# A change to a kernel

A Trainium2 kernel in raw Bass. Each change is traced through the code before it is run; then its result is given, and at the end why.

## The inputs

From the reference program:

~~~python
D_MODEL = 1024
BATCH = 1
SEQ = 512
DEPTH = 1
DEC_BATCH = 8
DEC_SEQ = 4
PAST_LEN = 256
PAGE_SIZE = 128
HEAD_DIM = 64
NSA_HEADS = D_MODEL // 128
NSA_KV_HEADS = 2
DSA_HEADS = D_MODEL // 128
DSA_KV_HEADS = 2
N_NSA_KV = 6
CMP_BLOCK = 32
CMP_STRIDE = 16
CMP_HIDDEN = 2 * HEAD_DIM
SEL_BLOCK = 64
N_SEL = 16
WINDOW = 512
IDX_HEADS = 4
IDX_DIM = 64
DSA_TOPK_MAX = 256
ROPE_THETA = 10000.0
Q_BLOCK = 128
EPS = 1e-6
NEG = -1e30
FORCED_SCORE = 1e4
IN_WIDTHS = (
    NSA_HEADS * HEAD_DIM,
    N_NSA_KV * NSA_KV_HEADS * HEAD_DIM,
    NSA_HEADS * 3,
    NSA_HEADS * HEAD_DIM,
    DSA_HEADS * HEAD_DIM,
    2 * DSA_KV_HEADS * HEAD_DIM,
    IDX_HEADS * IDX_DIM,
    IDX_DIM,
    IDX_HEADS,
    DSA_HEADS * HEAD_DIM,
    2 * D_MODEL,
)
IN_TOTAL = sum(IN_WIDTHS)
kernel_name = 'nsa_dsa_gated_hybrid_step'
_drawn_inputs = setup_inputs
def setup_inputs(seed: int = 0) -> dict:
    key = jax.random.key(seed)
    ks = jax.random.split(key, 20)
    f32 = jnp.float32
    n_pages = PAST_LEN // PAGE_SIZE
    n_used = DEC_BATCH * n_pages
    n_pool = n_used + (n_used + 3) // 4
    wb = min(WINDOW, PAST_LEN)
    width = NSA_HEADS * HEAD_DIM
    def nrm(k, shape, s=1.0):
        return jax.random.normal(k, shape, f32) * s
    page_table = jax.random.permutation(ks[0], n_pool)[:n_used].reshape(DEC_BATCH, n_pages).astype(jnp.int32)
    return {
        'x_prompt': nrm(ks[1], (BATCH, SEQ, D_MODEL)),
        'x_sample': nrm(ks[2], (DEC_BATCH, DEC_SEQ, D_MODEL)),
        'cache_nsa_kv': nrm(ks[3], (DEPTH, n_pool, PAGE_SIZE, 4, NSA_KV_HEADS, HEAD_DIM)),
        'cache_dsa_kv': nrm(ks[4], (DEPTH, n_pool, PAGE_SIZE, 2, DSA_KV_HEADS, HEAD_DIM)),
        'cache_dsa_idx_k': nrm(ks[5], (DEPTH, n_pool, PAGE_SIZE, IDX_DIM)),
        'state_nsa_win_kv': nrm(ks[6], (DEPTH, DEC_BATCH, wb, 2, NSA_KV_HEADS, HEAD_DIM)),
        'page_table': page_table,
        'c_prompt': nrm(ks[7], (BATCH, D_MODEL)),
        'c_sample': nrm(ks[8], (DEC_BATCH, D_MODEL)),
        'norm_g': 1.0 + nrm(ks[9], (DEPTH, D_MODEL), 0.02),
        'w_ada': nrm(ks[10], (DEPTH, D_MODEL, 3 * D_MODEL), 0.5 * D_MODEL ** -0.5),
        'b_ada': nrm(ks[11], (DEPTH, 3 * D_MODEL), 0.01),
        'w_in': nrm(ks[12], (DEPTH, D_MODEL, IN_TOTAL), D_MODEL ** -0.5),
        'cmp_pe': nrm(ks[13], (DEPTH, 2, CMP_BLOCK, HEAD_DIM), 0.1),
        'cmp_w1': nrm(ks[14], (DEPTH, 2, CMP_BLOCK * HEAD_DIM, CMP_HIDDEN), (CMP_BLOCK * HEAD_DIM) ** -0.5),
        'cmp_w2': nrm(ks[15], (DEPTH, 2, CMP_HIDDEN, HEAD_DIM), CMP_HIDDEN ** -0.5),
        'w_up_nsa': nrm(ks[16], (DEPTH, width, D_MODEL), width ** -0.5),
        'w_up_dsa': nrm(ks[17], (DEPTH, DSA_HEADS * HEAD_DIM, D_MODEL), (DSA_HEADS * HEAD_DIM) ** -0.5),
        'w_out': nrm(ks[18], (DEPTH, D_MODEL, D_MODEL), D_MODEL ** -0.5),
        'final_g': 1.0 + nrm(ks[19], (D_MODEL,), 0.02),
    }
def setup_inputs(seed=0):
    import zlib
    import numpy as np
    out = dict(_drawn_inputs(seed))
    spreads = {}
    factors = {'cache_nsa_kv': 4.409,
     'cache_dsa_kv': 2.688,
     'cache_dsa_idx_k': 3.016,
     'norm_g': 2.921,
     'b_ada': 4.218,
     'cmp_pe': 8.0,
     'cmp_w1': 3.86,
     'cmp_w2': 3.099,
     'final_g': 2.84}
    for name, (base, spread) in spreads.items():
        noise = np.random.default_rng([zlib.crc32(name.encode()), seed]).standard_normal(out[name].shape)
        drawn = base * np.exp(spread * noise) if base else spread * noise
        out[name] = jnp.asarray(drawn.astype(out[name].dtype))
    for name, factor in factors.items():
        out[name] = (out[name] * factor).astype(out[name].dtype)
    return out
~~~

## The kernel

This version passes the check below. Parts that the changes do not touch are left out, as marked.

~~~python
import math
from contextlib import ExitStack
import concourse.bass as bass
from concourse import mybir
F32 = mybir.dt.float32
F32R = mybir.dt.float32r
I32 = mybir.dt.int32
ALU = mybir.AluOpType
ACT = mybir.ActivationFunctionType
AX = mybir.AxisListType
P = 128
D = 1024
KT = D // P
SEQ = 512
NSEQ, NEW = 8, 4
NS = NSEQ * NEW
TOK = SEQ + NS
# ... lines 18 to 20 left out
NT = 5
# ... lines 22 to 46 left out
JOBS = [("T", i) for i in range(6)] + G_JOBS
G_EVAC = {"z": "a", "mn": "a", "md": "a", "un": "v", "ud": "v", "y": "v"}
PIECES = [2 if k in ("un", "ud") else 4 for k, _ in JOBS]
FIRST = [sum(PIECES[:i]) for i in range(len(JOBS) + 1)]
def _plan_aux():
    aux = []
    def add(at, kind, n, e):
# ... lines 54 to 118 left out
FIRST_OF = {w: min(i for i, u in enumerate(UNITS) if REAL[i] and owner(u) == w) for w in LAST_OF}
SAMPLE_OWNERS = [w for w in range(len(OWNERS)) if OWNERS[w][0] in "ND"]
KV_ORDER = [(u[1], u[2]) for u in UNITS if u[0] == "K"]
def kv_slot(b, T):
    return KV_ORDER.index((b, T)) % 2
LOADS = []
# ... lines 125 to 132 stand in the diff
        LOADS.extend([("w", job, 0), *extra, ("w", job, 1)])
    LOADS.append(("w", 6, 0))
    LOADS.extend(("kv", b, T) for b, T in KV_ORDER)
    LOADS.append(("w", 6, 1))
    for job in range(7, len(JOBS)):
        weights(job)
# ... lines 139 to 153 stand in the diff
N_DMAS = {"w": 1, "ada": 1, "cmpw": 1, "kv": 8}
def dmas_of(key):
    if key[0] == "w" and JOBS[key[1]][0] in ("un", "ud", "z"):
# ... lines 157 to 215 left out
def spread(ap, at, n):
    dims = [list(d) for d in ap.ap]
    return bass.AP(ap.tensor, ap.offset, dims[:at] + [[0, n]] + dims[at:])
def build(nc, a, o):
    ctx = ExitStack()
    with ctx:
        def sb(name, shape, dt=F32, st=ctx):
            return st.enter_context(nc.sbuf_tensor(name, shape, dt))
        def sem(name):
            return ctx.enter_context(nc.semaphore(name))
        tab = sb("tab", [P, NTAB])
        def tb(name, rows=P):
            return tab[0:rows, TAB[name][0]:TAB[name][1]]
        ident = tb("ident")
        hT = [sb(f"hT_{n}", [P, KT, TOK], F32R) for n in ("hi", "lo")]
# ... lines 231 to 240 left out
        gT = sb("norm_gT", [P, KT])
# ... lines 242 to 245 left out
        abc = ExitStack()
        qT = [sb(f"qT_{n}", [P, 4, SEQ], F32, abc) for n in ("plain", "rot", "dsa")]
        qTi = sb("qT_idx", [P, 2, SEQ], F32, abc)
        cached = sb("cached", [P, 2048], F32, abc)
        kT = [None, sb("kT_slc", [P, SEQ], F32, abc), cached[:, 0:SEQ], cached[:, SEQ:2 * SEQ]]
        kzi = sb("kz_idx", [P, 2, SEQ], F32, abc)
        knew = [None] + [sb(f"k_new_{n}", [P, NS], F32, abc) for n in ("slc", "win", "dsa")]
        kni = sb("k_new_idx", [HD, NS], F32, abc)
        ckT = sb("ckT", [P, 32], F32, abc)
# ... lines 255 to 261 stand in the diff
        selS = sb("sel_sample", [P, 2, NKS], F32, abc)
        ab = ExitStack()
        stg = sb("staging", [P, 3, NT * 512], F32, ab)
# ... lines 265 to 272 left out
        AB = sb("mod_AB", [P, 2, KT, 9], F32, ab)
# ... lines 274 to 294 left out
        yb = sb("y", [P, NT, D], F32, d)
        fgb = sb("final_g", [P, D], F32, d)
        gateP = sb("gate_prompt", [P, D], F32, d)
        xs = stg[:, :, :].rearrange("p a n -> p (a n)")[:, 0:NT * D].rearrange("p (t n) -> p t n", t=NT)
        mod = stg[:, 2, 0:2048]
# ... lines 300 to 305 stand in the diff
        ikTs = rTs[0:HD]
        iqz = qT[DSAQ][0:HD, 0:2, :].rearrange("p j n -> p (j n)")
        iqa = qT[DSAQ][0:HD, 2, 0:P]
        gateS = sg2[:, :, :].rearrange("p a n -> p (a n)")[:, 0:2 * P]
        gate_p = zs[:, :, :].rearrange("p a n -> p (a n)")[:, 0:D].rearrange("p (k n) -> p k n", k=KT)
        mod_part = relu_d[:, 0, :]
        psum = ctx.enter_context(nc.psum_tensor("psum", [P, 8, 512], F32))
        bank = [psum[:, i, :] for i in range(8)]
# ... lines 314 to 320 stand in the diff
        act_step, dve_step, pool_step = sem("act_step"), sem("dve_step"), sem("pool_step")
        zeroed = sem("zeroed")
        csilu, c_turned, cT_made = sem("csilu"), sem("c_turned"), sem("cT_made")
        small_made = sem("small_made")
# ... lines 325 to 331 stand in the diff
        score_added = sem("score_added")
        sdots_weighted, sel_made = sem("sdots_weighted"), sem("sel_made")
        stored = {n: sem(f"stored_{n}") for n in ("idx", "kv", "dkv", "win", "old", "y")}
        s_done, masked, exped = sem("scores_done"), sem("masked"), sem("exped")
        r_made, scaled = sem("r_made"), sem("scaled")
        pt_done, pt_copied = sem("pt_done"), sem("pt_copied")
        pv_done, o_copied = sem("pv_done"), sem("o_copied")
        oS_laid, oS_turned = sem("oS_laid"), sem("oS_turned")
        g_done, g_act, g_dve = sem("g_done"), sem("g_act"), sem("g_dve")
        z_mul, oz_hi, oz_lo = sem("z_mul"), sem("oz_hi"), sem("oz_lo")
        m_made, mT_hi, mT_lo = sem("m_made"), sem("mT_hi"), sem("mT_lo")
        in_fg, in_xy = sem("in_fg"), sem("in_xy")
        gate_spread, gate_done, gate_made = sem("gate_spread"), sem("gate_done"), sem("gate_made")
        y_sum, y_sq, y_ms, y_root, y_rec = sem("y_sum"), sem("y_sq"), sem("y_ms"), sem("y_root"), sem("y_rec")
        y_scaled, y_left, y_right = sem("y_scaled"), sem("y_left"), sem("y_right")
        LAST = len(JOBS) - 1
        def arrived(eng, key):
            i = LOAD_AT[key]
            eng.wait_ge(loaded[slot(i)], 16 * sum(dmas_of(LOADS[k]) for k in range(i + 1) if slot(k) == slot(i)))
# ... lines 351 to 380 left out
        G0 = 6
        POOL_SPLITS = FIRST[G0]
        GA, GV = [0], [0]
        for kind, _ in G_JOBS:
# ... lines 385 to 394 left out
        def tile_ready(eng, job, t):
# ... lines 396 to 398 left out
            elif g >= 0 and G_JOBS[g][0] != "y":
                each = blocks_of(job)
                if t % each == each - 1:
                    eng.wait_ge(piece_used, FIRST[job] + t // each + 1)
                else:
                    eng.wait_ge(g_done, g_signals(g) + t // 2 + 1)
            elif t == 4:
                eng.wait_ge(q_done, 2 * SAMPLED.index(job) + 2)
            elif t == 3:
                eng.wait_ge(piece_used, FIRST[job + 1])
            elif g < 0:
                eng.wait_ge(t_done, 3 * job + t + 1)
# ... lines 411 to 419 left out
        def piece(n):
            job = max(j for j in range(len(JOBS)) if FIRST[j] <= n)
            q = n - FIRST[job]
            w = T_JOBS[JOBS[job][1]][1] if JOBS[job][0] == "T" else 512
            return ("w", job, q // 2), q % 2, w
        def w_part(which, n, w):
            if n >= FIRST[LAST]:
                at = 1024 * (n - FIRST[LAST])
                return hT[which][:, :, :].rearrange("p k n -> p (k n)")[:, at:at + 1024]
            return whl[which][n % 2][:, :, :].rearrange("p k n -> p (k n)")[:, 0:2 * w]
        def split_views(n, which):
            key, half, w = piece(n)
# ... lines 432 to 442 left out
        def h_flat(i, k):
            return rope_b[:, i % 2, :] if k < KT else hS[:, :, :]
        def by_group(x):
            return x.rearrange("p (g j d) -> p g j d", g=2, j=4)
        def by_pair(x):
            return x.rearrange("p (j g d) -> p g j d", g=2, j=4)
# ... lines 449 to 454 stand in the diff
        def moves(kind, n, src, copy):
            if kind == "qi":
                return copy(qTi[:, n, 0:SEQ], src[:, :])
# ... lines 458 to 497 left out
        def _(sp):
            sp.dma_start(c_raw[0:1, :], a["c_prompt"]).then_inc(in_c, 16)
            sp.dma_start(c_raw[1:9, :], a["c_sample"]).then_inc(in_c, 16)
            sp.dma_start(tab[:, 0:TAB_A], a["tables"][:, 0:TAB_A]).then_inc(in_tab, 16)
            sp.dma_start(ng8, a["norm_g"].rearrange("l (k p) -> (l k) p", p=P)).then_inc(in_small, 16)
            sp.dma_start(pe32, a["cmp_pe"][0].rearrange("s (i r) d -> (s i) (r d)", r=2)).then_inc(in_small, 16)
            sp.dma_start(bada[:, :], a["b_ada"].rearrange("l (c n) -> (l c) n", c=6)).then_inc(in_small, 16)
            sp.dma_start(pages[:, :], a["page_table"].rearrange("s n -> (s n)").rearrange("(a n) -> a n", a=1)).then_inc(in_pages, 16)
# ... lines 506 to 508 left out
            def cached_rows(step):
                if step == 0:
                    sp.wait_ge(in_pages, 16)
                else:
                    sp.wait_ge(aux_done, AUX_AT[("ikT", 3) if step == 1 else ("raw", (0, 3))] + 1)
# ... lines 514 to 524 left out
            for i, key in enumerate(LOADS):
# ... lines 526 to 529 left out
                if kind == "w" and x == LAST:
                    sp.wait_ge(piece_used, FIRST[LAST - 1])
                elif former is not None:
                    old = LOADS[former]
                    if old[0] == "w":
                        sp.wait_ge(lo_made, FIRST[old[1]] + 2 * old[2] + 2)
                        if old[1] in SAMPLED:
                            sp.wait_ge(q_done, 2 * SAMPLED.index(old[1]) + old[2] + 1)
                    elif old[0] == "kv":
                        sp.wait_ge(pv_done, ORD[UNITS.index(("S", *old[1:]))] + 1)
                    elif old[0] == "cmpw":
                        sp.wait_ge(aux_done, AUX_AT[("hid", old[1])] + 1)
# ... lines 542 to 550 stand in the diff
                    job, c = JOBS[x]
                    if job in ("un", "ud"):
                        w = a["w_up_nsa" if job == "un" else "w_up_dsa"][0]
                        for g in range(2):
                            sp.dma_start(st[64 * g:64 * g + 64, :].rearrange("p (j n) -> p j n", j=4),
                                         w[256 * g:256 * g + 256, 512 * c:512 * c + 512]
                                         .rearrange("(j d) n -> d j n", j=4)).then_inc(loaded[s], 16)
# ... lines 558 to 566 left out
                    if job == "z":
                        v = st[:, :].rearrange("p (k g n) -> p k g n", k=KT, g=2)
                        for g in range(2):
                            lo = at + 256 * g + P * e
                            sp.dma_start(v[:, :, g, :], w[:, lo:lo + P].rearrange("(k p) n -> p k n", p=P))\
                                .then_inc(loaded[s], 16)
                    elif job in ("mn", "md"):
                        sp.dma_start(st[:, :].rearrange("p (k n) -> p k n", k=KT),
                                     w[:, at + 256 * e:at + 256 * e + 256].rearrange("(k p) n -> p k n", p=P))\
                            .then_inc(loaded[s], 16)
                    else:
                        sp.dma_start(st[:, 0:4 * n].rearrange("p (k n) -> p k n", k=4),
                                     w[512 * e:512 * e + 512, at:at + n].rearrange("(k p) n -> p k n", p=P))\
                            .then_inc(loaded[s], 16)
                elif kind == "ada":
                    sp.dma_start(st[:, :].rearrange("p (k n) -> p k n", k=4),
                                 a["w_ada"][0][512 * e:512 * e + 512, 512 * x:512 * x + 512]
                                 .rearrange("(k p) n -> p k n", p=P)).then_inc(loaded[s], 16)
                elif kind == "cmpw":
                    sp.dma_start(st[:, :].rearrange("p (i n) -> p i n", i=16),
                                 a["cmp_w1"][0][x].rearrange("(i p) n -> p i n", p=P)).then_inc(loaded[s], 16)
                else:
                    v = st[:, :].rearrange("p (n c) -> p n c", n=8)
                    if x == WIN:
                        sp.dma_start(v, a["state_nsa_win_kv"][0, 4 * e:4 * e + 4]
                                     .rearrange("s (h p) x g d -> p (s h) (x g d)", p=PAGE)).then_inc(loaded[s], 16)
                        continue
                    for n in range(8):
                        pg = bass.ds(page(8 * e + n), 1)
                        src = a["cache_nsa_kv"][0, pg, :, 2:4] if x == SLC else a["cache_dsa_kv"][0, pg]
                        sp.dma_start(v[:, n, :], src.rearrange("a p x g d -> (a p) (x g d)")).then_inc(loaded[s], 16)
            for t in TILES:
                dst = o["y_s"].rearrange("s t n -> (s t) n") if t == 4 else o["y_p"][0, P * t:P * t + P]
                sp.wait_ge(y_left, place(t) + 1)
                sp.dma_start(dst[:, 0:512], yb[0:rows(t), t, 0:512]).then_inc(stored["y"], 16)
                sp.wait_ge(y_right, place(t) + 1)
                sp.dma_start(dst[:, 512:1024], yb[0:rows(t), t, 512:1024]).then_inc(stored["y"], 16)
            for name in ("idx", "kv", "dkv", "win"):
                sp.wait_ge(stored[name], 32)
            sp.wait_ge(stored["old"], 16)
            sp.wait_ge(stored["y"], 32 * NT)
        @block.gpsimd
        def _(pool):
# ... lines 610 to 620 left out
            def split_lo(n):
                pool.wait_ge(hi_made, n + 1)
                arrived(pool, piece(n)[0])
                if n >= 2:
                    pool.wait_ge(piece_used, n - 1)
# ... lines 626 to 633 stand in the diff
                                   a["state_nsa_win_kv"][0, :, NEW:PAST].rearrange("s w x g d -> s (w x g d)"))\
                        .then_inc(stored["old"], 16)
                for n in before_evac(job):
                    if n < POOL_SPLITS:
                        split_lo(n)
                c0, H = ROPED[job]
                for t in TILES:
# ... lines 641 to 647 left out
                    pool.tensor_tensor(dst, dst, rb, ALU.add).then_inc(roped, 1)
# ... lines 649 to 651 left out
                pool.wait_ge(roped, NT * (job + 1))
# ... lines 653 to 686 left out
            for t in TILES:
                pool.wait_ge(y_sq, place(t) + 1)
                y = yb[0:rows(t), t, 0:512]
                pool.tensor_tensor(y, y, fgb[0:rows(t), 0:512], ALU.mult).then_inc(y_scaled, 1)
        @block.tensor
        def _(pe):
            mm = pe.matmul
            def three(out, left, right, first, last, **kw):
                mm(out, left[0], right[0], start=first, stop=False, skip_group_check=True)
                mm(out, left[1], right[0], start=False, stop=False, skip_group_check=True)
                return mm(out, left[0], right[1], start=False, stop=last, skip_group_check=True)
# ... lines 698 to 704 left out
            pe.transpose(bank[6][:, 8:40], pe32, ident[0:32, 0:32]).then_inc(c_turned, 1)
            def modulation(c, e, out, alone):
                if e == 0:
                    mm(out[0:32, :], tb("brow", 6)[:, 32 * c:32 * c + 32], bada[:, :], start=True, stop=False,
                       skip_group_check=True)
                arrived(pe, ("ada", c, e))
                w = staged(("ada", c, e))[:, :].rearrange("p (k n) -> p k n", k=4)
                for k in range(4):
                    last = mm(out[32 * k:32 * k + 32, :], cT[:, 4 * e + k, :], w[:, k, :],
                              start=(k > 0 if e == 0 else alone), stop=(alone or e == 1), skip_group_check=True)
                return last
            def turn_x(k):
                for t in range(4):
                    last = pe.transpose(bank[k][:, P * t:P * t + P], xs[:, t, P * k:P * k + P], ident)
# ... lines 719 to 749 stand in the diff
                if JOBS[job] == ("y", 0):
                    left = mS
                    pe.wait_ge(mT_lo, 4 * e + 4)
                    if not e:
                        g_read(pe, job - G0 - 1, 2)
                        g_read(pe, job - G0 - 2, 2)
                elif JOBS[job] == ("y", 1):
                    left = mS
                    if not e:
                        g_read(pe, job - G0 - 1, place(4))
# ... lines 760 to 766 stand in the diff
                    right = staged(("w", job, e))[:, w * (k % 4):w * (k % 4) + w]
                    for q, at, cols in sample_parts(job, right):
                        n = math.prod(cols.shape[1:])
                        out = bank[4][NS * q:NS * q + NS, at:at + n]
                        last = mm(out if len(cols.shape) == 2 else out.rearrange("p (g d) -> p g d", g=2),
                                  left[:, k, :], cols, start=(k == 0 and at == 0), stop=(k == KT - 1), skip_group_check=True)
                last.then_inc(q_done, 1)
            def token_major(job, left):
                for n in range(FIRST[job], FIRST[job + 1]):
# ... lines 776 to 783 stand in the diff
                    for e in range(2):
# ... lines 785 to 794 stand in the diff
                        for i in range(2):
                            k = 2 * q + i
                            last = three(bank[t][:, 0:w], [x[:, k, P * t:P * t + P] for x in left],
                                         [w_part(x, n, w)[:, i * w:i * w + w] for x in range(2)],
                                         q == 0 and i == 0, final and i == 1)
# ... lines 800 to 809 stand in the diff
            def last_job(left):
                job, w = LAST, 512
                samples(job, 0)
                samples(job, 1)
                for t in range(4):
                    g_read(pe, job - G0 - 1, place(t))
                    for q in range(4):
                        n = FIRST[job] + q
                        if t == 0:
                            pe.wait_ge(lo_made, n + 1)
# ... lines 820 to 837 left out
            def feature_major(job):
# ... lines 839 to 842 left out
                for n in range(FIRST[job], FIRST[job + 1]):
                    pe.wait_ge(lo_made, n + 1)
# ... lines 845 to 865 left out
                    last.then_inc(piece_used, 1)
# ... lines 867 to 872 left out
            def aux(slot):
                for i, (at, kind, n, _) in enumerate(AUX):
# ... lines 875 to 882 left out
                    elif kind == "modT":
                        aux_wait(pe, "mod", n)
# ... lines 885 to 887 left out
                    elif kind == "qi":
                        pe.wait_ge(roped, NT * (J_IDX + 1))
# ... lines 890 to 898 left out
                    elif kind in ("k", "kn"):
                        job, c0 = {SLC: (J_KV, 256), DSA: (J_DKV, 0), WIN: (J_WIN, 0)}[n]
                        pe.wait_ge(roped, NT * (job + 1))
# ... lines 902 to 927 left out
                    elif kind in ("q", "qs"):
# ... lines 929 to 932 left out
                        else:
                            pe.wait_ge(roped, NT * (job + 1))
# ... lines 935 to 978 left out
                    elif kind == "selx":
                        pe.wait_ge(sel_made, 1)
                        last = mm(out[:, 0:NKS], tb("expand", NS)[:, P * n:P * n + P], scoreS[:, :], start=True,
                                  stop=True)
                    elif kind == "grow":
                        pe.wait_ge(t_act, act_tiles(J_WIN, 3))
# ... lines 985 to 992 stand in the diff
            def banks_free(u):
                read = 0
                for h in range(AT[u], AT[u + 1]):
                    if h < 4:
                        pe.wait_ge(t_dve, NT * (G0 - 1) + place(h) + 1)
# ... lines 998 to 1005 left out
            def scores(u):
# ... lines 1007 to 1015 left out
                if kind == "T":
                    pe.wait_ge(roped, NT * (J_DKV + 1))
                    turn_tiles(out[0], lambda t: stg_tile(STG[J_DKV], t)[:, 0:P]).then_inc(s_done, 1)
                    pe.transpose(out[1][:, 0:NS], stg_tile(STG[J_DKV], 4)[:, 0:P], ident[0:NS, 0:NS]).then_inc(s_done, 1)
                elif kind == "P":
# ... lines 1021 to 1023 left out
                    for g in range(2):
                        half = slice(64 * g, 64 * g + 64)
# ... lines 1026 to 1107 left out
            def turn_samples(u):
                for w, n in LAST_OF.items():
                    if n == u and OWNERS[w][0] in "ND":
                        T = OWNERS[w][1]
                        pe.wait_ge(oS_laid, SAMPLE_OWNERS.index(w) + 1)
                        pe.transpose(bank[6 + w % 2][:, P:2 * P], oS[:, T, :], ident).then_inc(oS_turned, 1)
# ... lines 1114 to 1132 left out
        def _(act):
# ... lines 1134 to 1136 left out
            def tell(s):
                told[id(s)] = told.get(id(s), 0) + 1
                latest[:] = [s, told[id(s)]]
                return s, 1
# ... lines 1141 to 1146 left out
            for t in range(NT):
                src = a["x_sample"].rearrange("s t n -> (s t) n") if t == 4 else a["x_prompt"][0, P * t:P * t + P]
                act.dma_start(xs[0:rows(t), t, :], src).then_inc(in_x[t], 16)
            act.wait_ge(in_c, 32)
            A(rb_all[0:9, :], c_raw[0:9, :], ACT.Silu).then_inc(*tell(csilu))
            for t in range(NT):
# ... lines 1153 to 1155 left out
                A(rTs[0:rows(t), 0:4, :], xs[0:rows(t), t, :].rearrange("p (a n) -> p a n", a=4), ACT.Square,
                  accum_out=norm[0:rows(t), t:t + 1])\
                    .then_inc(*tell(squared))
# ... lines 1159 to 1170 stand in the diff
                if n >= FIRST[LAST]:
                    act.wait_ge(piece_used, FIRST[LAST - 1])
                elif n >= 2:
                    act.wait_ge(piece_used, n - 1)
# ... lines 1175 to 1186 stand in the diff
                    for h in range(4):
                        last = A(iwr[NS * h:NS * h + NS, :], bank[4][NS * h:NS * h + NS, P + h:P + h + 1], ACT.Copy)
                elif job == J_KV:
                    for q in (0, 1, 3):
                        A(st[:, P * q:P * q + P], quarter[q], ACT.Copy)
                    last = A(V[SLC][0:NS, 4, :], quarter[3], ACT.Copy)
                elif job == J_NQ:
                    last = A(stg_quarters(2), bank[4][:, 0:P], ACT.Copy)
                else:
                    A(st[:, P:2 * P], quarter[1], ACT.Copy)
                    last = A(V[DSA if job == J_DKV else WIN][0:NS, 4, :], quarter[1], ACT.Copy)
                    if job == J_WIN:
                        last = A(gates[0:NS, 4, :], quarter[2][:, 0:24], ACT.Sigmoid)
                return last
            def read_tiles(job):
# ... lines 1202 to 1210 stand in the diff
                    act.wait_ge(aux_done, aux_last_read(J_NQ))
                for t in TILES:
                    r = rows(t)
# ... lines 1214 to 1233 left out
            def aux(slot):
                for i, (at, kind, n, e) in enumerate(AUX):
# ... lines 1236 to 1256 left out
                    if kind == "mod":
                        A(mod_part, src[:, :], ACT.Copy).then_inc(*tell(aux_act))
# ... lines 1259 to 1262 left out
                    if kind == "selx":
                        A(selS[:, n, :], src[:, 0:NKS], ACT.Copy).then_inc(*tell(aux_act))
                        continue
                    moves(kind, n, src, lambda o, x: A(o, x, ACT.Copy)).then_inc(*tell(aux_act))
# ... lines 1267 to 1275 left out
            for i in range(len(UNITS) + LAG):
                u = i - LAG
                if u >= 0 and REAL[u]:
                    kind, b = UNITS[u][:2]
                    act.wait_ge(pt_done, TURNS[u] + 1)
                    if ORD[u] == 0:
                        act.wait_ge(stored["win"], 32)
# ... lines 1283 to 1294 left out
                if i < len(UNITS):
# ... lines 1296 to 1300 left out
                    if kind == "K":
                        act.wait_ge(s_done, AT[i] + 2)
                        act.wait_ge(roped, NT * G0)
                        own()
                        m = KV_ORDER.index((b, UNITS[i][2]))
                        if m >= 2:
                            act.wait_ge(s_done, AT[UNITS.index(("S", *KV_ORDER[m - 2])) + 1])
                        A(kTs[:, m % 2, 2:4, :].rearrange("p s n -> p (s n)"), src[1][:, :], ACT.Copy)\
                            .then_inc(*tell(exped))
                    elif kind == "T":
                        act.wait_ge(s_done, AT[i] + 2)
                        own()
                        A(knew[DSA][:, :], src[1][:, 0:NS], ACT.Copy).then_inc(*tell(exped))
# ... lines 1314 to 1319 left out
            for job in range(G0, len(JOBS)):
# ... lines 1321 to 1330 left out
                for t in range(4 if kind != "y" else 0):
                    if t % blocks_of(job) == 0:
                        split_hi(FIRST[job] + t // blocks_of(job) + 2)
                    if kind == "z":
# ... lines 1335 to 1341 left out
                        A(oz[0][:, n, :], oT[:, n, :], ACT.Copy).then_inc(*tell(oz_hi))
# ... lines 1343 to 1348 left out
                    elif kind == "ud":
                        act.wait_ge(m_made, 4 * c + t + 1)
                        own()
                        A(mT[0][:, 4 * c + t, :], mt[:, t, :], ACT.Copy).then_inc(*tell(mT_hi))
                if kind == "y":
                    for n in before_evac(job):
                        split_hi(n)
                    for i, t in enumerate(TILES):
                        r = rows(t)
                        act.wait_ge(y_sum, NT * c + i + 1)
# ... lines 1359 to 1373 left out
        def _(dve):
            told = {}
            latest = []
            def tell(s):
                told[id(s)] = told.get(id(s), 0) + 1
                latest[:] = [s, told[id(s)]]
                return s, 1
# ... lines 1381 to 1386 left out
            tt, ts, stt, cp = dve.tensor_tensor, dve.tensor_scalar, dve.scalar_tensor_tensor, dve.tensor_copy
            dve.wait_ge(c_turned, 1)
            dve.wait_ge(zeroed, 1)
            cp(cT[:, :, 0:9], bank[5][:, 0:72].rearrange("p (k n) -> p k n", k=KT)).then_inc(*tell(cT_made))
# ... lines 1391 to 1395 left out
            dve.wait_ge(squared, NT)
            ts(norm[:, 8:12], norm[:, 0:4], 1.0 / D, EPS, ALU.mult, ALU.add).then_inc(*tell(ms_made))
            ts(norm[0:NS, 12:13], norm[0:NS, 4:5], 1.0 / D, EPS, ALU.mult, ALU.add).then_inc(*tell(ms_made))
            dve.wait_ge(rooted, 1)
            link(dve.reciprocal(norm[:, 24:28], norm[:, 16:20]))
            link(dve.reciprocal(norm[0:NS, 28:29], norm[0:NS, 20:21]))
            for t in range(NT):
# ... lines 1403 to 1435 stand in the diff
                dve.wait_ge(hi_made, n + 1)
                arrived(dve, piece(n)[0])
                for dst, src, hi in split_views(n, 1):
                    last = tt(dst, src, hi.bitcast(F32), ALU.subtract)
                last.then_inc(*tell(lo_made))
# ... lines 1441 to 1447 stand in the diff
                if job == J_DQ:
                    dve.wait_ge(stored["kv"], 32)
                    dve.wait_ge(aux_done, aux_last_read(J_KV))
                if job in (J_DKV, J_WIN):
                    dve.wait_ge(aux_done, aux_last_read(J_NQ))
                for t in TILES:
# ... lines 1454 to 1481 left out
                    tt(rb[..., 32:64], x[..., 0:32], sin[..., 32:64], ALU.mult).then_inc(*tell(t_dve))
            def aux(slot):
                for i, (at, kind, n, e) in enumerate(AUX):
# ... lines 1485 to 1488 left out
                    if kind == "dots":
# ... lines 1490 to 1497 left out
                        stt(out=score[:, t - 1, 0:m], in0=relu_d[:, d % 2, 0:m], scalar=iw[:, t, h:h + 1], in1=acc,
                            op0=ALU.mult, op1=ALU.add).then_inc(*tell(score_added))
                        continue
                    if kind == "sdots":
                        aux_wait(dve, "sdots", 0)
                        dve.wait_ge(t_act, act_tiles(J_IDX, 3))
                        ts(relu_s[:, :], relu_s[:, :], iwr[:, 0:1], None, ALU.mult).then_inc(*tell(sdots_weighted))
# ... lines 1505 to 1507 left out
                    if kind == "modT":
# ... lines 1509 to 1513 left out
                        if e == 0:
                            cp(dst, part_t).then_inc(*tell(aux_dve))
                        else:
                            tt(dst, dst, part_t, ALU.add).then_inc(*tell(aux_dve))
# ... lines 1518 to 1524 left out
                    if kind == "ssum":
                        tt(scoreS[:, :], src[0:NS, 0:NKS], tb("midx", NS), ALU.add).then_inc(*tell(aux_dve))
# ... lines 1527 to 1530 left out
                    elif kind == "si":
# ... lines 1532 to 1535 left out
                        cp(dst, src[0:HD, 0:P].rearrange("p (h s t) -> p h s t", h=4, s=NSEQ)).then_inc(*tell(aux_dve))
                    else:
                        moves(kind, n, src, lambda o, x: cp(o, x)).then_inc(*tell(aux_dve))
# ... lines 1539 to 1572 left out
            def mask_max(u):
# ... lines 1574 to 1576 left out
                if kind == "T":
                    dve.wait_ge(s_done, AT[u] + 1)
                    cp(kT[DSA][:, :], src[0][:, :]).then_inc(*tell(masked))
                    return
                if kind == "K":
                    m = KV_ORDER.index((b, UNITS[u][2]))
                    dve.wait_ge(s_done, AT[u] + 1)
                    dve.wait_ge(roped, NT * G0)
                    dve.wait_ge(stored["win"], 32)
                    if m >= 2:
                        dve.wait_ge(s_done, AT[UNITS.index(("S", *KV_ORDER[m - 2])) + 1])
                    cp(kTs[:, m % 2, 0:2, :].rearrange("p s n -> p (s n)"), src[0][:, :]).then_inc(*tell(masked))
# ... lines 1589 to 1616 left out
            def copy_turned(u):
# ... lines 1618 to 1621 left out
                if ORD[u] == 0:
                    dve.wait_ge(stored["win"], 32)
# ... lines 1624 to 1630 left out
            def copy_out(w):
# ... lines 1632 to 1637 left out
                if kind in "nd":
                    cp(oT[:, j + (4 if kind == "d" else 0), 0:SEQ], src[:, :]).then_inc(*tell(o_copied))
# ... lines 1640 to 1775 left out
~~~

## The check

Each version is built for the chip and then run in the instruction-level simulator with its race detector on. The run must end, and the outputs must be finite and agree with the reference within bounds. A version can fail by a data race, a semaphore race, a deadlock, NaN or inf, wrong values, a read of memory that it has not written, or a refusal by the build. The simulator fills memory that was never written with NaN and refuses most reads of bytes that still belong to an earlier tile.

## Change 1, to the kernel above

~~~diff
--- before.py
+++ after.py
@@ -125,8 +125,10 @@
 def _plan_loads():
     def weights(job):
         LOADS.extend(("w", job, e) for e in range(PIECES[job] // 2))
-    LOADS.extend(("ada", c, e) for c in range(4) for e in range(2))
-    weights(0)
+    for c, e in ((0, 0), (2, 0), (1, 1), (3, 1)):
+        LOADS.extend(("ada", c, h) for h in range(2))
+        if c >= 2:
+            LOADS.append(("w", 0, e))
     for job, extra in ((1, [("ada", 4, 0)]), (2, []),
                        (3, [("cmpw", 0, 0), ("ada", 4, 1)]),
                        (4, [("cmpw", 1, 0), ("ada", 5, 0)]), (5, [("ada", 5, 1)])):
@@ -139,15 +141,20 @@
 _plan_loads()
 TILES = (4, 0, 1, 2, 3)
 SAMPLED = [i for i, x in enumerate(JOBS) if x[0] in "Ty"]
-SAMPLES_AT = {0: (2, 2), SAMPLED[-2]: (1, 3)}
+SAMPLES_AT = {SAMPLED[-2]: (1, 3)}
 SLOTS = 2
-FIRST_SLOTS, N_FIRST = 4, 8
-H_ORDER = [0, 1, KT, *range(2, KT)]
-CACHED_BEFORE = [("w", 1, 0), ("w", 3, 0), ("cmpw", 1, 0)]
+CHUNKS = (0, 2, 1, 3)
+FIRST_SLOTS, N_FIRST = 4, 10
+H_ORDER = [0, 1, 2, 3, 4, 5, KT, 6, 7]
+CACHED_BEFORE = [("w", 1, 1), ("w", 3, 0), ("cmpw", 1, 0)]
 def slot(i):
     if LOADS[i][:2] == ("w", len(JOBS) - 1):
         return 2 + LOADS[i][2]
-    return i % (FIRST_SLOTS if i < N_FIRST else SLOTS)
+    if LOADS[i][:2] == ("w", 0):
+        return FIRST_SLOTS + LOADS[i][2]
+    if i < N_FIRST:
+        return 2 * (CHUNKS.index(LOADS[i][1]) % 2) + LOADS[i][2]
+    return i % SLOTS
 def before_in_slot(i):
     return max((k for k in range(i) if slot(k) == slot(i)), default=None)
 LOAD_AT = {key: i for i, key in enumerate(LOADS)}
@@ -255,7 +262,8 @@
         ckS = sb("ck_sample", [P, NSEQ * NCS], F32, abc)
         cvP = sb("cv_prompt", [32, P], F32, abc)
         cvS = sb("cv_sample", [16, NSEQ, P], F32, abc)
-        V = [None] + [sb(f"v_{n}", [P, NT, P], F32, abc) for n in ("slc", "win", "dsa")]
+        V_all = sb("v_slc_win_dsa", [P, 3, NT, P], F32, abc)
+        V = [None] + [V_all[:, i] for i in range(3)]
         qS = [sb(f"q_sample_{n}", [P, 2 * P], F32, abc) for n in ("plain", "rot", "dsa")]
         score = sb("score", [P, 3, SEQ], F32, abc)
         scoreS = sb("score_sample", [NS, NKS], F32, abc)
@@ -300,6 +308,7 @@
         rb_all = rope_b[:, :, :].rearrange("p a n -> p (a n)")
         c_raw = relu_d[:, :, :].rearrange("p a n -> p (a n)")
         ring = stage + [qT[q][:, :, :].rearrange("p j n -> p (j n)") for q in (PLAIN, ROT)]
+        ring += [V_all[:, :, :, :].rearrange("p b t n -> p (b t n)"), score[:, :, :].rearrange("p t n -> p (t n)")]
         rTs = rT[:, :, R_SAMPLE:R_SAMPLE + PAST]
         ng8 = aT[0:8, 0:P]
         pe32 = aT[0:32, P:2 * P]
@@ -314,7 +323,7 @@
         in_tab, in_tab2, in_c, in_small, in_w2, in_cached = sem("in_tab"), sem("in_tab2"), sem("in_c"), sem("in_small"), sem("in_w2"), sem("in_cached")
         in_x = [sem(f"in_x{t}") for t in range(NT)]
         in_pages = sem("in_pages")
-        loaded = [sem(f"loaded{i}") for i in range(FIRST_SLOTS)]
+        loaded = [sem(f"loaded{i}") for i in range(FIRST_SLOTS + 2)]
         pe_freed = sem("pe_freed")
         hi_made, lo_made = sem("hi_made"), sem("lo_made")
         piece_used = sem("piece_used")
@@ -325,7 +334,7 @@
         mod_done, mod_copied = sem("mod_done"), sem("mod_copied")
         ab_done, ab_made = sem("ab_done"), sem("ab_made")
         squared, ms_made, rooted, xn_made = sem("squared"), sem("ms_made"), sem("rooted"), sem("xn_made")
-        x_turned, h_made, h_hi, h_lo = sem("x_turned"), sem("h_made"), sem("h_hi"), sem("h_lo")
+        x_turned, xs_turned, h_made, h_hi, h_lo = sem("x_turned"), sem("xs_turned"), sem("h_made"), sem("h_hi"), sem("h_lo")
         t_done, t_dve, t_act, q_done = sem("t_done"), sem("t_dve"), sem("t_act"), sem("q_done")
         roped = sem("roped")
         aux_done, aux_act, aux_dve = sem("aux_done"), sem("aux_act"), sem("aux_dve")
@@ -449,6 +458,8 @@
         def before_evac(job):
             if job >= LAST - 1:
                 return range(FIRST[job] + 2, FIRST[-1]) if job < LAST else ()
+            if job == 0:
+                return (FIRST[1],)
             return range(FIRST[job] + 2, FIRST[job + 1] + 1)
         def after_evac(job):
             return range(FIRST[job + 1] + 1, FIRST[job + 1] + 2) if job < LAST - 1 else ()
@@ -542,9 +553,9 @@
                     elif old[1] >= 4:
                         sp.wait_ge(aux_done, AUX_AT[("mod", old[1:])] + 1)
                     elif old[2]:
-                        sp.wait_ge(mod_done, old[1] + 1)
+                        sp.wait_ge(mod_done, CHUNKS.index(old[1]) + 1)
                     else:
-                        sp.wait_ge(pe_freed, old[1] + 1)
+                        sp.wait_ge(pe_freed, CHUNKS.index(old[1]) + 1)
                 s = slot(i)
                 st = staged(key)
                 if kind == "w":
@@ -626,8 +637,8 @@
                 for dst, src, hi in split_views(n, 1):
                     last = pool.tensor_tensor(dst, src, hi.bitcast(F32), ALU.subtract)
                 last.then_inc(lo_made, 1)
-            split_lo(0)
-            split_lo(1)
+            for n in range(FIRST[1]):
+                split_lo(n)
             for job in range(6):
                 if job == 1:
                     pool.dma_start(o["win_s"][0, :, 0:PAST - NEW].rearrange("s w x g d -> s (w x g d)"),
@@ -719,31 +730,58 @@
                 last.then_inc(x_turned, 1)
             pe.wait_ge(cT_made, 1)
             pe.wait_ge(small_made, 1)
-            for c in range(4):
-                if c >= 2:
-                    pe.wait_ge(mod_copied, c - 1)
-                modulation(c, 0, bank[5 + c % 2], False).then_inc(pe_freed, 1)
-                modulation(c, 1, bank[5 + c % 2], False).then_inc(mod_done, 1)
-                if c == 1:
-                    for t in range(NT):
-                        pe.wait_ge(xn_made, t + 1)
-                    for k in range(KT):
-                        last = pe.transpose(bank[7][:, 256 + NS * k:256 + NS * k + NS], xs[0:NS, 4, P * k:P * k + P],
-                                            ident[0:NS, 0:NS])
-                    last.then_inc(x_turned, 1)
-                    turn_x(0)
-                elif c == 2:
-                    turn_x(1)
-                    turn_x(2)
+            def turn_mod(half):
+                pe.wait_ge(mod_copied, 2 * half + 2)
+                if half:
+                    pe.wait_ge(ab_made, 1)
+                for w in range(2):
+                    for k in range(4 * half, 4 * half + 4):
+                        last = mm(bank[7][:, 16 * (w * KT + k):16 * (w * KT + k) + 9],
+                                  mod[:, D * w + P * k:D * w + P * k + P], tb("gsel"), start=True, stop=True)
+                last.then_inc(ab_done, 1)
+            def first_job(k):
+                n, i = k // 2, k % 2
+                _, _, w = piece(n)
+                if not i:
+                    pe.wait_ge(lo_made, n + 1)
+                pe.wait_ge(h_lo, H_ORDER.index(k) + 1)
+                for t in range(4):
+                    if not k:
+                        pe.wait_ge(h_made, H_ORDER.index(t) + 1)
+                    last = three(bank[t][:, 0:w], [x[:, k, P * t:P * t + P] for x in hT],
+                                 [w_part(x, n, w)[:, i * w:i * w + w] for x in range(2)], k == 0, k == KT - 1)
+                    if k == KT - 1 and t < 3:
+                        last.then_inc(t_done, 1)
+                if i:
+                    last.then_inc(piece_used, 1)
+            modulation(0, 0, bank[5], False).then_inc(pe_freed, 1)
+            modulation(0, 1, bank[5], False).then_inc(mod_done, 1)
+            for t in range(NT):
+                pe.wait_ge(xn_made, t + 1)
+            turn_x(0)
+            modulation(2, 0, bank[6], False).then_inc(pe_freed, 1)
+            turn_x(1)
+            turn_x(2)
+            modulation(2, 1, bank[6], False).then_inc(mod_done, 1)
+            for k in range(KT):
+                last = pe.transpose(bank[7][:, 256 + NS * k:256 + NS * k + NS], xs[0:NS, 4, P * k:P * k + P],
+                                    ident[0:NS, 0:NS])
+            last.then_inc(xs_turned, 1)
+            turn_mod(0)
             turn_x(3)
             turn_x(4)
-            pe.wait_ge(mod_copied, 4)
-            for w in range(2):
-                for k in range(KT):
-                    last = mm(bank[7][:, 16 * (w * KT + k):16 * (w * KT + k) + 9],
-                              mod[:, D * w + P * k:D * w + P * k + P], tb("gsel"), start=True, stop=True)
-            last.then_inc(ab_done, 1)
+            first_job(0)
+            first_job(1)
+            pe.wait_ge(mod_copied, 1)
+            modulation(1, 0, bank[5], False).then_inc(pe_freed, 1)
+            modulation(1, 1, bank[5], False).then_inc(mod_done, 1)
+            first_job(2)
+            modulation(3, 0, bank[6], False).then_inc(pe_freed, 1)
+            modulation(3, 1, bank[6], False).then_inc(mod_done, 1)
+            pe.wait_ge(mod_copied, 3)
             turn_x(5)
+            turn_mod(1)
+            first_job(3)
             turn_x(6)
             def samples(job, e):
                 left = hS
@@ -760,7 +798,7 @@
                 elif job and not e:
                     pe.wait_ge(t_dve, NT * (job - 1) + place(4) + 1)
                 elif not job and not e:
-                    pe.wait_ge(h_made, H_ORDER.index(4) + 1)
+                    pe.wait_ge(h_made, H_ORDER.index(KT) + 1)
                 _, _, w = piece(FIRST[job])
                 arrived(pe, ("w", job, e))
                 for k in range(4 * e, 4 * e + 4):
@@ -776,8 +814,6 @@
                     pe.wait_ge(lo_made, n + 1)
                     q = n - FIRST[job]
                     _, _, w = piece(n)
-                    if job == 0:
-                        pe.wait_ge(h_lo, H_ORDER.index(2 * q + 1) + 1)
                     if JOBS[job] == ("y", 0):
                         pe.wait_ge(mT_lo, 2 * q + 2)
                     final = n == FIRST[job + 1] - 1
@@ -785,10 +821,8 @@
                         if q == SAMPLES_AT.get(job, (0, 2))[e]:
                             samples(job, e)
                     for t in range(4):
-                        if q == 0 and 0 < job < G0:
+                        if q == 0 and job < G0:
                             pe.wait_ge(t_dve, NT * (job - 1) + place(t) + 1)
-                        if q == 0 and job == 0:
-                            pe.wait_ge(h_made, H_ORDER.index(t) + 1)
                         if q == 0 and JOBS[job] == ("y", 0):
                             g_read(pe, job - G0 - 1, t // 2)
                             g_read(pe, job - G0 - 2, t // 2)
@@ -800,10 +834,7 @@
                         if final and t < 3:
                             last.then_inc(t_done if job < G0 else g_done, 1)
                     last.then_inc(piece_used, 1)
-                    if q == 0 and job == 0:
-                        pe.wait_ge(h_made, H_ORDER.index(KT) + 1)
-                        turn_x(7)
-                    elif q == 0 and job < G0:
+                    if q == 0 and job < G0:
                         aux(job)
                     if JOBS[job] == ("y", 0) and q in (1, 2):
                         residual_gate(q - 1)
@@ -985,8 +1016,16 @@
                         last = mm(out[:, 0:24], tb("expand", NS)[:, P * n:P * n + P], gates[0:NS, 4, :], start=True,
                                   stop=True)
                     last.then_inc(aux_done, 1)
+            first_job(4)
+            pe.wait_ge(h_made, H_ORDER.index(KT) + 1)
+            turn_x(7)
+            first_job(5)
+            samples(0, 0)
+            samples(0, 1)
+            first_job(6)
+            first_job(7)
             pe.wait_ge(in_tab2, 16)
-            for job in range(G0):
+            for job in range(1, G0):
                 token_major(job, hT)
             def keys(b, t):
                 return NCP if b == CMP else P * (t + 1)
@@ -1159,12 +1198,13 @@
             act.wait_ge(ms_made, 2)
             A(norm[:, 16:20], norm[:, 8:12], ACT.Sqrt)
             A(norm[0:NS, 20:21], norm[0:NS, 12:13], ACT.Sqrt).then_inc(*tell(rooted))
-            for c in range(4):
-                act.wait_ge(mod_done, c + 1)
-                if c == 3:
+            def copy_mod(i):
+                c = CHUNKS[i]
+                act.wait_ge(mod_done, i + 1)
+                if i == 3:
                     act.dma_start(tab[:, TAB_A:NTAB], a["tables"][:, TAB_A:NTAB]).then_inc(in_tab2, 16)
                     act.dma_start(w2[:, :, :], a["cmp_w2"][0].rearrange("s p d -> p s d")).then_inc(in_w2, 16)
-                A(mod[:, 512 * c:512 * c + 512], bank[5 + c % 2][:, :], ACT.Copy).then_inc(*tell(mod_copied))
+                A(mod[:, 512 * c:512 * c + 512], bank[5 + i % 2][:, :], ACT.Copy).then_inc(*tell(mod_copied))
             def split_hi(n):
                 own()
                 arrived(act, piece(n)[0])
@@ -1175,12 +1215,25 @@
                 for dst, src, _ in split_views(n, 0):
                     last = A(dst, src, ACT.Copy)
                 last.then_inc(*tell(hi_made))
-            split_hi(0)
-            split_hi(1)
-            for i, k in enumerate(H_ORDER):
+            def h_high(i):
+                k = H_ORDER[i]
                 act.wait_ge(h_made, i + 1)
                 own()
                 A(h_part(hT[0], k), h_flat(i, k), ACT.Copy).then_inc(*tell(h_hi))
+            copy_mod(0)
+            copy_mod(1)
+            split_hi(0)
+            split_hi(1)
+            for i in range(4):
+                h_high(i)
+            copy_mod(2)
+            copy_mod(3)
+            split_hi(2)
+            h_high(4)
+            h_high(5)
+            split_hi(3)
+            for i in range(6, KT + 1):
+                h_high(i)
             def read_samples(job, st):
                 quarter = [bank[4][NS * q:NS * q + NS, 0:P] for q in range(4)]
                 if job == J_IDX:
@@ -1202,9 +1255,10 @@
                 if not ACT_READS[job]:
                     return
                 if job == J_KV:
-                    act.wait_ge(x_turned, KT + 1)
+                    act.wait_ge(x_turned, KT)
+                    act.wait_ge(xs_turned, 1)
                 if job == J_NQ:
-                    act.wait_ge(ab_done, 1)
+                    act.wait_ge(ab_done, 2)
                 if job == J_DKV:
                     act.wait_ge(aux_done, aux_last_read(J_NQ))
                 if job == J_WIN:
@@ -1403,33 +1457,53 @@
                 r = rows(t)
                 ts(xs[0:r, t, :], xs[0:r, t, :], norm[0:r, 24 + t:25 + t], None, ALU.mult).then_inc(*tell(xn_made))
             dve.wait_ge(small_made, 1)
-            dve.wait_ge(ab_done, 1)
-            mod_ps = bank[7][:, 0:256].rearrange("p (w k n) -> p w k n", w=2, k=KT)[:, :, :, 0:9]
-            cp(AB[:, 0], mod_ps[:, 0])
-            stt(out=AB[:, 1], in0=mod_ps[:, 1], scalar=1.0, in1=spread(gT[:, :], 2, 9), op0=ALU.add, op1=ALU.mult)\
-                .then_inc(*tell(ab_made))
-            dve.wait_ge(ab_made, 1)
+            def make_ab(half):
+                dve.wait_ge(ab_done, half + 1)
+                mod_ps = bank[7][:, 0:256].rearrange("p (w k n) -> p w k n", w=2, k=KT)[:, :, 4 * half:4 * half + 4, 0:9]
+                cp(AB[:, 0, 4 * half:4 * half + 4], mod_ps[:, 0])
+                stt(out=AB[:, 1, 4 * half:4 * half + 4], in0=mod_ps[:, 1], scalar=1.0,
+                    in1=spread(gT[:, 4 * half:4 * half + 4], 2, 9), op0=ALU.add, op1=ALU.mult)\
+                    .then_inc(*tell(ab_made))
+                dve.wait_ge(ab_made, half + 1)
             def lo_of_h(i):
                 own()
                 dve.wait_ge(h_hi, i + 1)
                 k = H_ORDER[i]
                 tt(h_part(hT[1], k), h_flat(i, k), h_part(hT[0], k).bitcast(F32), ALU.subtract).then_inc(*tell(h_lo))
-            for i, k in enumerate(H_ORDER):
+            def make_h(i):
+                k = H_ORDER[i]
                 if k == KT:
-                    dve.wait_ge(x_turned, 1)
+                    dve.wait_ge(xs_turned, 1)
                     own()
                     tmp = h_flat(i, k).rearrange("p k (s t) -> p k s t", s=NSEQ)
                     link(tt(tmp, bank[7][:, 256:256 + KT * NS].rearrange("p (k s t) -> p k s t", k=KT, s=NSEQ),
                             spread(AB[:, 1, :, 1:9], 3, NEW), ALU.mult))
                     tt(tmp, tmp, spread(AB[:, 0, :, 1:9], 3, NEW), ALU.add).then_inc(*tell(h_made))
                 else:
-                    dve.wait_ge(x_turned, k + 2)
+                    dve.wait_ge(x_turned, k + 1)
                     own()
                     ts(h_flat(i, k), bank[k][:, :], AB[:, 1, k, 0:1], AB[:, 0, k, 0:1], ALU.mult, ALU.add)\
                         .then_inc(*tell(h_made))
-                if i:
-                    lo_of_h(i - 1)
-            lo_of_h(KT)
+            make_ab(0)
+            make_h(0)
+            make_h(1)
+            lo_of_h(0)
+            make_h(2)
+            lo_of_h(1)
+            make_h(3)
+            lo_of_h(2)
+            lo_of_h(3)
+            make_ab(1)
+            make_h(4)
+            make_h(5)
+            lo_of_h(4)
+            lo_of_h(5)
+            make_h(6)
+            make_h(7)
+            lo_of_h(6)
+            make_h(8)
+            lo_of_h(7)
+            lo_of_h(8)
             dve.wait_ge(in_tab2, 16)
             def split_lo(n):
                 own()
@@ -1441,7 +1515,8 @@
             def read_tiles(job):
                 c0, H = ROPED[job]
                 if job == J_IDX:
-                    dve.wait_ge(x_turned, KT + 1)
+                    dve.wait_ge(x_turned, KT)
+                    dve.wait_ge(xs_turned, 1)
                 if job == J_NQ:
                     dve.wait_ge(stored["idx"], 32)
                     dve.wait_ge(aux_done, aux_last_read(J_IDX))
~~~

### Trace

1. Hunks in order.
   - `_plan_loads`: ada chunks go 0, 2, 1, 3, with the job 0 weights between.
   - Constants: `SAMPLES_AT`, `CHUNKS`, `N_FIRST` 10, `H_ORDER`, `CACHED_BEFORE`, `slot`.
   - `V` becomes views of `V_all`. `ring` gains `V_all` and `score` as slots 4 and 5, with two more `loaded` semaphores and `xs_turned`.
   - `before_evac(0)` is one piece. SP waits use `CHUNKS.index`. Pool splits four pieces first.
   - PE: `turn_mod`, `first_job`, a new prologue, and a tail before `range(1, G0)`.
   - ACT: `copy_mod`, `h_high`. DVE: `make_ab`, `make_h`. The `x_turned` waits drop to `KT` plus `xs_turned`.

2. Loads by index: 0,1 = ada 0; 2,3 = ada 2; 4 = w(0,0); 5,6 = ada 1; 7,8 = ada 3; 9 = w(0,1); 10 = w(1,0); 11 = ada(4,0); 12 = w(1,1). Slots: 0,1,2,3,4,0,1,2,3,5,0,1,0. Load 5 waits `pe_freed` 1, load 6 `mod_done` 1, load 7 `pe_freed` 2, load 8 `mod_done` 2, load 10 `pe_freed` 3, load 11 `mod_done` 3. Loads 4 and 9 have no former. PE issues chunks in order 0, 2, 1, 3, so each count names the right chunk. Load 12 needs `lo_made` 6 and `q_done` 3, which is `samples(1, 0)` at q 0. The last job's loads still get slot numbers 2 and 3 for `loaded`, and `arrived` sums by slot. The counts agree.

3. Do slots 4 and 5 hold the weights? `V_all` is 3*5*128 = 1920 floats and `score` is 3*512 = 1536. A `T` load writes `st[:, 0:4 * n]`, so n must not exceed 384 for `score`. The width of job 0 is left out. The index job carries 256 + 64 + 4 = 324 columns by `IN_WIDTHS`, 1296 floats, and `J_IDX` is the one whose DVE staging waits for the x transposes, which marks it as first. It fits.

4. Who overwrites slots 4 and 5? Printed writers are `V[SLC][0:NS, 4, :]` in ACT's `J_KV` read, and `score[:, t - 1, 0:m]` in DVE's dots. Readers of the weights are ACT's hi split, Pool's lo split and PE's `samples(0, e)`. PE passes `lo_made` 4 and both samples before `first_job(6)`, so anything behind job 1 or an aux increment comes after all three. Pool's opening lines are left out; an early clear of these buffers is not visible.

5. Banks 5 and 6. Chunk 0 goes to bank 5 and chunk 2 to 6; ACT copies `bank[5 + i % 2]` for i = 0, 1, 2, 3, which is banks 5, 6, 5, 6. Chunk 1 into bank 5 waits `mod_copied` 1. Chunk 3 into bank 6 has no wait of its own: can it overwrite chunk 2? `turn_mod(0)` already waited for `mod_copied` 2 on the same queue. `turn_x(5)` follows `mod_copied` 3, and `turn_x(6)` follows the wait for 4 in `turn_mod(1)`. All ordered.

6. Bank 7. The sample transposes fill 256:512 and `turn_mod(0)` writes columns 16*(w*8+k) for k 0..3 from chunk 0 (w = 0) and chunk 2 (w = 1, columns 1024:1536). Those are the copied ones. `make_ab(0)` reads after `ab_done` 1; PE's next write there is `turn_mod(1)`, behind `ab_made` 1. Does its `start=True` spoil earlier columns? The Trainium skill's PSUM page says the flag clears bits, not data, and nothing accumulates here. `turn_x(7)` waits `h_made` 7, after the sample h has read bank 7. DVE reads and PE writes never meet.

7. Banks 0 to 3. `first_job(0)` overwrites bank t after `h_made` t+1, for t = 0..3. `make_h(0..3)` needs AB for k 0..3 and `x_turned` 1..4. Every other PE write between the first-job steps goes to banks 4 to 7, so the open groups keep their bits. Bank 4 holds x chunk 4 until `h_made` 5; `samples(0, 0)` waits for 7.

8. `rope_b[:, i % 2]`: make 2 follows lo 0, make 3 follows lo 1, make 4 follows lo 2, make 5 follows lo 3. i = 6 is `KT` and uses `hS`. i = 7 (k = 6) takes half 1 after lo 5, and i = 8 (k = 7) takes half 0 after lo 4. `lo_of_h` waits `h_hi`, so ACT's read is finished as well. `own()` covers DVE's own predecessor. No value is lost.

9. Possible cycle among ACT, Pool, PE and DVE?
   - ACT: mods 0 and 1, `split_hi(0)`, `split_hi(1)`, highs 0..3. These need `mod_done` 2, load 4 and `make_h(0..3)`. PE reaches `turn_x(4)` with no dependence on ACT beyond `mod_copied` 2.
   - PE: `first_job(0)`, `(1)` use `lo_made` 1 and `h_lo` 1, 2; then chunk 1, `first_job(2)` with `lo_made` 2, chunk 3. ACT copies both, PE runs `turn_x(5)`, `turn_mod(1)`, `first_job(3)`.
   - ACT `split_hi(2)` needs `piece_used` 1. Highs 4, 5 need `make_ab(1)`, `ab_done` 2, `x_turned` 6. `split_hi(3)` needs `piece_used` 2, from `first_job(3)`.
   - PE `first_job(4)`: `lo_made` 3 and `h_lo` 5. Then `h_made` 7, which DVE gives after lo 5. `first_job(5)` uses `h_lo` 6.
   - DVE `make_h(7)` needs `x_turned` 7, `make_h(8)` needs 8, from `turn_x(7)`. `first_job(6)` needs `h_lo` 8, `first_job(7)` needs 9.
   Every wait is met by something earlier.

10. Pieces: Pool and ACT take 0..3, then 4 before and 5 after job 0's evacuation, then 6, 7, 8. Piece 2 reuses `whl[...][0]` after `piece_used` 1. No piece is skipped or repeated. `first_job` gives three `t_done` and four `piece_used`, and `samples(0, e)` two `q_done`, matching `tile_ready` for tiles 0..2, 3 and 4.

11. `cached_rows` step 0 moves before w(1,1) and waits only `in_pages`. Could `aux(1)` need it while SP sits in load 12's waits? The placing lines are left out; if the step is issued ahead of the `former` wait, as the name says, it is free. Even the reverse order needs only `samples(1, 0)`, issued before `aux(1)`, and pieces 4 and 5, which do not depend on the aux.

12. Staging. `xs` fills stages 0 and 1, `mod` stage 2. DVE's `J_IDX` and ACT's `J_KV` wait `x_turned` 8 and `xs_turned` 1; ACT's `J_NQ` waits `ab_done` 2. `copy_mod(2)` writes columns 512:1024 and `turn_mod(0)` reads 0:512 and 1024:1536, which are disjoint. The removed `in_tab2` position is harmless: `gsel` was read ahead of it before too, and it still precedes job 1.

13. Weighing: banks, double buffers, counts and load slots all close. The riskiest new access is the weight DMA into `V_all` and `score`, closed by PE's `lo_made` waits and `samples(0, e)` before any job 1 signal; the remaining doubt is unseen early writers of those buffers. The forecast is that the run ends with correct values.

Verdict before the run: it passes the check (chance of passing: 82 in 100).

### Result

The version passed the check. It also gave the right result on a Trainium2 chip.

## Why change 1 passed

A near version failed with a data race:

~~~text
PsumBankConflict: PSUM bank conflict (core 0): DVE READ(psum) and the earlier PE WRITE(psum) both use PSUM bank 7, partitions 0-31, and nothing orders them: the earlier instruction is PE instruction #64 and engine DVE is only synchronized with PE instructions through #52.
Prior Instruction I-1865 :  PE Matmult out=[dt.float32@psum_set+4064:[[4096, 128], [1, 32]]] in=[dt.float32@tab_set:[[2786, 32], [1, 32]], dt.float32@staging_set+4992:[[7680, 32], [1, 128]]] start_tensor_calc=True stop_tensor_calc=True is_transpose=True tile_size=(32, 128) tile_position=(0, 0)  update:S[xs_turned]++1
[cut]
~~~

From that version to this one:

~~~diff
--- before.py
+++ after.py
@@ -764,11 +764,11 @@
             turn_x(2)
             modulation(2, 1, bank[6], False).then_inc(mod_done, 1)
-            turn_x(3)
-            turn_mod(0)
-            turn_x(4)
             for k in range(KT):
                 last = pe.transpose(bank[7][:, 256 + NS * k:256 + NS * k + NS], xs[0:NS, 4, P * k:P * k + P],
                                     ident[0:NS, 0:NS])
             last.then_inc(xs_turned, 1)
+            turn_mod(0)
+            turn_x(3)
+            turn_x(4)
             first_job(0)
             first_job(1)
~~~

Bank 7 is where it could most easily break. The sample transposes write columns 256 to 511, while `make_ab(0)` reads `mod_ps` below column 256. The columns are disjoint, but the PSUM skill page forbids two engines in one bank and quadrant at once, whatever the address.

In this version the transposes and their `xs_turned` increment stand before `turn_mod(0)`. DVE's `dve.wait_ge(ab_done, half + 1)` therefore covers both. PE's next write to bank 7, `turn_mod(1)`, waits for `ab_made` 1. The write after that, `turn_x(7)`, waits for `h_made` 7, after the sample h has been read.

The near version issued `turn_mod(0)`, then `turn_x(4)`, then the transposes. DVE was ordered only through PE #52, which fits the last matmul of `turn_mod(0)`: 4 transposes of `turn_x(4)` and 8 sample transposes lead to #64. The named output, 4064 = 3584 + 256 + 32 * 7, is the k = 7 transpose, and it updates `xs_turned`. The message prints only the write; the DVE reader is likely one of the two reads in `make_ab(0)`. The rule is in both the skill page and the message. Moving the block closes the conflict. The near version on a chip: not run.

The trace in hindsight. The forecast was right. Step 6 decided it: it names the bank 7 writes and both waits, but does not say that the transposes' place ahead of `turn_mod(0)` is what orders them with `make_ab(0)`. False: step 4, "PE passes `lo_made` 4 and both samples before `first_job(6)`"; the `lo_made` 4 wait is inside `first_job(6)`. Step 4's list of printed writers is also incomplete: ACT's `read_samples` writes `V[DSA if job == J_DKV else WIN][0:NS, 4, :]` too, which lies in `V_all`. Step 9, "no dependence on ACT beyond `mod_copied` 2"; PE also waits for `xn_made`, which follows ACT's `rooted`. Step 12, "The removed `in_tab2` position"; PE's wait was kept, and job 0 moved ahead of it. Step 3's job 0 width was inferred; steps 4 and 11 left Pool's opening and the placing of `cached_rows` open. The pass settles those doubts for this version.

To carry over. When matmuls or transposes are reordered around a semaphore that releases a reader, list every later write to the same PSUM bank and quadrant, disjoint columns included, and find the wait that keeps it from the read.
